# A change to a kernel

A Trainium2 kernel in raw Bass. Each change is traced through the code before it is run; then its result is given, and at the end why.

## The inputs

From the reference program:

~~~python
D_MODEL = 1024
BATCH = 1
SEQ = 256
DEPTH = 2
DEC_BATCH = 8
DEC_SEQ = 4
PAST_LEN = 1024
PAGE_SIZE = 128
N_EVEN = (DEPTH + 1) // 2
N_ODD = DEPTH // 2
HD_A = 64
D_A = D_MODEL // 2
H_A = D_A // HD_A
MOBA_BLOCK = 256
MOBA_TOPK = 3
Q_CHUNK = 16
N_BUCKETS = 32
MAX_DISTANCE = 128
C_CONV = D_MODEL // 2
CONV_W = 31
D_IN_EVEN = 3 * D_A + 2 * C_CONV
D_MIX_EVEN = D_A + C_CONV
D_GM = D_MODEL
GM_CHUNK = 128
G_C = 8
CG = D_GM // G_C
N_MEM = 256
H_X = 4
HD_X = D_MODEL // H_X
N_EXPERTS = 16
N_GROUPS = 4
EPG = N_EXPERTS // N_GROUPS
TOP_K = 2
D_FF = 512
ALPHA = (2 * DEPTH) ** 0.25
BETA = (8 * DEPTH) ** -0.25
LN_EPS = 1e-5
kernel_name = 'hybrid_moba_conv_gmlp_moe_decoder_step'
~~~

The reference program's inputs, by name, type and shape:

~~~text
x_prompt: float32 [1, 256, 1024]
x_sample: float32 [8, 4, 1024]
cache_k: float32 [1, 80, 128, 8, 64]
cache_v: float32 [1, 80, 128, 8, 64]
state_conv: float32 [1, 8, 30, 512]
cache_mem_k: float32 [2, 8, 256, 4, 256]
cache_mem_v: float32 [2, 8, 256, 4, 256]
page_table: int32 [8, 8]
mem_prompt: float32 [1, 256, 1024]
rel_bias: float32 [32, 8]
w_in_even: float32 [1, 1024, 2560]
conv_w: float32 [1, 31, 512]
conv_b: float32 [1, 512]
conv_ln_g: float32 [1, 512]
conv_ln_b: float32 [1, 512]
w_out_even: float32 [1, 1024, 1024]
w_in_odd: float32 [1, 1024, 2048]
sgu_ln_g: float32 [1, 1024]
sgu_ln_b: float32 [1, 1024]
sgu_w: float32 [1, 8, 128, 128]
sgu_b: float32 [1, 8, 128]
w_out_odd: float32 [1, 1024, 1024]
w_xq: float32 [2, 1024, 1024]
w_xkv: float32 [2, 1024, 2048]
w_xo: float32 [2, 1024, 1024]
w_router: float32 [1024, 16]
router_bias: float32 [16]
w_exp_gate: float32 [2, 16, 1024, 512]
w_exp_up: float32 [2, 16, 1024, 512]
w_exp_down: float32 [2, 16, 512, 1024]
ln_g: float32 [2, 3, 1024]
ln_b: float32 [2, 3, 1024]
~~~

## The kernel

This version passes the check below. Parts that the changes do not touch are left out, as marked.

~~~python
from contextlib import ExitStack
import numpy as np
import concourse.bass as bass
from concourse import mybir
ALU = mybir.AluOpType
ACT = mybir.ActivationFunctionType
X = mybir.AxisListType.X
F32 = mybir.dt.float32
I32 = mybir.dt.int32
P = 128
D = 1024
SEQ = 256
DB, DS = 8, 4
NTOK = SEQ + DB * DS
S0 = SEQ
DEPTH = 2
# ... lines 17 to 20 left out
CC, CW = 512, 31
NB_BUCKET, MAXDIST = 32, 128
NMEM, HX, HDX = 256, 4, 256
NE, NG, EPG, DFF = 16, 4, 4, 512
FT = D // P
ALPHA = (2 * DEPTH) ** 0.25
EPS = 1e-5
NEG = -1e30
# ... lines 29 to 38 stand in the diff
    n = np.maximum(n, 0)
    half = NB_BUCKET // 2
    nf = np.maximum(n, 1).astype(np.float32)
# ... lines 42 to 44 left out
def shape_constants():
    c = np.zeros((P, NCONST), np.float32)
    c[:, C_ID:C_ID + P] = np.eye(P)
    row = np.arange(P)
    b4, q = row // 32, row % 4
    for g in range(2):
        for b in range(DB):
            for j in range(DS):
                seen = (b == 4 * g + b4) & (j <= q)
                c[:, C_OWN + 32 * g + 4 * b + j] = np.where(seen, 0.0, NEG)
    c[:, C_IDX:C_IDX + 4] = np.arange(1, 5)
# ... lines 56 to 61 stand in the diff
        t[32 * j + bucket(n)[n >= 0], T_OH4 + np.arange(380)[n >= 0]] = 1
        k = np.arange(PAST)
        t[32 * j + bucket(PAST + j - k), T_OHS + k] = 1
# ... lines 65 to 74 stand in the diff
        u += [("K", 4 * g + b) for b in range(4)] + [("V", 4 * g + b) for b in range(4)]
    for l in range(DEPTH):
# ... lines 77 to 85 left out
def tile_order():
    t = []
    def add(stage, n, owners):
        t.extend((stage, i, owners[i % len(owners)]) for i in range(n))
# ... lines 90 to 114 left out
    for l in range(DEPTH):
# ... lines 116 to 137 left out
        for b in range(4, 8):
            add(f"xkt{l}{b}", 4, "vs")
        add(f"xspt{l}1", 1, "v")
        add(f"xo{l}", 8, "v")
# ... lines 142 to 155 stand in the diff
    return t
PTPO = [("pt", 0), ("pt", 1), ("pt", 2), ("pt", 3), ("po", 0), ("pt", 4), ("pt", 5), ("po", 1),
        ("pt", 6), ("pt", 7), ("po", 2), ("po", 3)]
XPTPO = [("xpt", 0), ("xpt", 1), ("xpo", 0), ("xpt", 2), ("xpo", 1), ("xpt", 3), ("xpo", 2), ("xpo", 3)]
# ... lines 160 to 166 stand in the diff
    UIDX = {u: i for i, u in enumerate(units)}
    tiles = tile_order()
    TIDX = {(s, i): n for n, (s, i, _) in enumerate(tiles)}
    OWNER = [o for _, _, o in tiles]
    CUM = {"v": [0], "s": [0]}
# ... lines 172 to 174 left out
    with ExitStack() as ctx:
        def sb(name, shape, dt=F32):
            return ctx.enter_context(nc.sbuf_tensor(name, shape, dt))
        def sem(name):
            return ctx.enter_context(nc.semaphore(name))
        ring = sb("ring", [P, SLOTS, UNIT])
        xT = sb("xT", [P, FT, NTOK])
        zT = sb("zT", [P, FT, NTOK])
        mixT = sb("mixT", [P, FT, NTOK])
        qT = sb("qT", [P, FT, NTOK])
# ... lines 185 to 198 stand in the diff
        psN = ctx.enter_context(nc.psum_tensor("psN", [P, 512], F32))
        psV = ctx.enter_context(nc.psum_tensor("psV", [P, 512], F32))
        def view(off, *shape):
            n = int(np.prod(shape))
            v = arena[:, off:off + n]
            if len(shape) == 2:
                return v.rearrange("p (a b) -> p a b", b=shape[1])
            if len(shape) == 3:
                return v.rearrange("p (a b c) -> p a b c", b=shape[1], c=shape[2])
            return v
        ident = cst[:, C_ID:C_ID + P]
# ... lines 210 to 218 left out
        xtok = view(7168, 3, 1024)
# ... lines 220 to 225 left out
        SBIAS = view(15160, 1024)
        OBIAS = view(16184, 2, 32)
# ... lines 228 to 233 stand in the diff
        XPTS = view(512, 2, 128)
# ... lines 235 to 238 left out
        XPT = view(10240, 2, 512)
# ... lines 240 to 251 stand in the diff
        WLD = view(12800, 8, 128)
        BSG = view(13824, 8, 128)
        WBD = arena[0:32, 14848:15104].rearrange("p (g t) -> p g t", g=8)
# ... lines 255 to 258 left out
        acc_full = sem("acc_full")
        emptied = {"v": sem("emptied_by_dve"), "s": sem("emptied_by_act")}
# ... lines 261 to 266 left out
        in_misc = sem("in_router_bias")
        in_pages = sem("in_pages")
        ones_set = sem("ones_set")
# ... lines 270 to 282 left out
        squared = sem("squared")
        std_ready = sem("std_ready")
        scaled = sem("scaled")
        x_ready = sem("x_ready")
# ... lines 287 to 292 left out
        sq_v = sem("v_squared")
        std_v = sem("v_std")
        scl_v = sem("v_scaled")
# ... lines 296 to 305 stand in the diff
        w_masked = sem("w_masked")
        mixed = sem("mixed")
        out_even = sem("out_even")
        out_mem = sem("out_mem")
# ... lines 310 to 316 stand in the diff
            eng.wait_ge(acc_full, TIDX[stage, i] + 1)
        def bank_free(pe, stage, i):
            n = TIDX[stage, i] - NACC
            if n >= 0:
                o = OWNER[n]
                pe.wait_ge(emptied[o], CUM[o][n + 1])
        def evacuated(eng, stage, i):
            n = TIDX[stage, i]
            eng.wait_ge(emptied[OWNER[n]], CUM[OWNER[n]][n + 1])
        def owned(who, stage, n):
            return [i for i in range(n) if OWNER[TIDX[stage, i]] == who]
        def slot(u):
            return ring[:, u % SLOTS, :]
# ... lines 330 to 334 left out
        def arrived(eng, u, more=0):
            eng.wait_ge(unit_in[u % SLOTS], LANDED[u] + more)
        def xr(nth):
            return 8 * (nth + 1)
        READER = {("in_even", 0): ("q", 3), ("in_even", 1): ("k", 3), ("in_even", 2): ("v", 2),
# ... lines 340 to 344 left out
        for l in range(DEPTH):
            for n in range(2):
                READER["out", l, n] = (f"o{l}", 4 * n + 3)
                READER["xq", l, n] = (f"xq{l}", 4 * n + 3)
# ... lines 349 to 362 stand in the diff
        block = ctx.enter_context(nc.Block())
        @block.sync
        def _(sp):
            sp.dma_start(xtok[:, 0:2, :], x_prompt[0].rearrange("(t p) d -> p t d", p=P)).then_inc(in_x, 16)
            sp.dma_start(xtok[0:32, 2, :], x_sample.rearrange("b s d -> (b s) d")).then_inc(in_x, 16)
            sp.dma_start(pages[:, :], page_table.rearrange("(a b) n -> a (b n)", a=1)).then_inc(in_pages, 16)
            def mat(w, n):
                return w[:, 512 * n:512 * n + 512].rearrange("(k p) n -> p k n", p=P)
            def load(u, dst8):
# ... lines 372 to 395 left out
                sp.dma_start(dst8, src).then_inc(s, 16)
            u = 0
            while u < len(units):
                if units[u][0] == "K" and units[u][1] == 0:
                    sp.wait_ge(in_pages, 16)
# ... lines 401 to 405 left out
                l = units[u][1]
                def expert_pair(i, first):
                    for j in range(6):
# ... lines 409 to 415 stand in the diff
                        sp.dma_start(slot(u + j).rearrange("p (k n) -> p k n", k=k),
                                     w[l, bass.ds(e, 1)].rearrange("a (k p) n -> p (a k) n", p=P))\
# ... lines 418 to 423 left out
        def _(pe):
            def mm(out, lhsT, rhs, first, last):
                return pe.matmul(out, lhsT, rhs, start=first, stop=last)
            def project(stage, u, rhs, j0, ready=None, cols=NTOK):
                W = slot(u).rearrange("p (k n) -> p k n", k=8)
                arrived(pe, u)
                for j in range(4):
                    bank_free(pe, stage, j0 + j)
                    for k in range(8):
                        if ready and j == 0:
# ... lines 434 to 444 stand in the diff
            for i in range(8):
                bank_free(pe, "x", i)
# ... lines 447 to 449 left out
                last.then_inc(acc_full, 1)
# ... lines 451 to 454 left out
            last.then_inc(acc_full, 1)
# ... lines 456 to 458 left out
            last.then_inc(acc_full, 1)
# ... lines 460 to 483 left out
            W = slot(2).rearrange("p (k n) -> p k n", k=8)
# ... lines 485 to 532 left out
            def sample_values(g):
# ... lines 534 to 545 left out
                for b4 in range(4):
                    b = 4 * g + b4
                    u = UIDX["V", b]
                    V = slot(u).rearrange("p (k n) -> p k n", k=8)
# ... lines 550 to 589 left out
            mean_tile("cmean", mixT[:, 4:8, :], ones_c, 4, lambda k: pe.wait_ge(conv_step, 8 * (CW - 1) + 2 * k + 2))
            mean_tile("cvar", zT, ones_c, 4, lambda k: pe.wait_ge(sq_c, 1))
            sample_values(1)
            def cross(l):
                nth = 3 * l + 1
                u0 = UIDX["xkv", l, 0]
                def mem_keys(i):
                    u = u0 + i // 2
                    W = slot(u).rearrange("p (k n) -> p k n", k=8)
                    arrived(pe, u)
                    bank_free(pe, f"mk{l}", i)
                    for c in range(2):
                        j = 2 * (i % 2) + c
                        for k in range(8):
# ... lines 604 to 617 stand in the diff
                    mem_keys(i)
                for i in range(4):
                    n, t = i // 2, i % 2
                    u = u0 + 2 + n
                    W = slot(u).rearrange("p (k n) -> p k n", k=8)
# ... lines 623 to 626 left out
                    last.then_inc(acc_full, 1)
# ... lines 628 to 665 left out
                def values(g):
# ... lines 667 to 674 left out
                    for b4 in range(4):
                        b = 4 * g + b4
                        u = UIDX["mem", l, b]
                        V = slot(u).rearrange("p (c t n) -> p c t n", c=2, n=1024)[:, 1]
# ... lines 679 to 687 left out
                for s, i in XPTPO:
# ... lines 689 to 703 left out
                    last.then_inc(acc_full, 1)
# ... lines 705 to 709 left out
                for i in range(4):
# ... lines 711 to 718 stand in the diff
                    a = min(P * t, NTOK - P)
                    for k in range(8):
                        if t == 0:
# ... lines 722 to 786 stand in the diff
                        for g in range(4):
                            last = pe.transpose(ACC("wm", i)[:, P * g:P * g + P], WLD[:, 4 * i + g, :], ident)
                        last.then_inc(acc_full, 1)
                    for i in range(6):
                        t, half = i // 2, i % 2
                        n = P if t < 2 else 32
                        bank_free(pe, "vtok", i)
                        for f in range(4):
                            if i < 2:
                                pe.wait_ge(vn_ready, 4 * half + f + 1)
                            last = pe.transpose(ACC("vtok", i)[0:n, P * f:P * f + P],
                                                vT[:, 4 * half + f, P * t:P * t + n], ident)
                        last.then_inc(acc_full, 1)
# ... lines 800 to 821 left out
            for i in range(6):
                t, half = i // 2, i % 2
# ... lines 824 to 828 left out
        def evac(eng, who, stage, n, body):
            for i in owned(who, stage, n):
                full(eng, stage, i)
                body(i, ACC(stage, i)).then_inc(emptied[who], 1)
# ... lines 833 to 840 left out
        def common(eng, who, between=lambda: None):
            copy, scale = copier(eng, who), scaler(eng, who)
# ... lines 843 to 859 left out
            return dict(
# ... lines 861 to 877 left out
                mktok=lambda l: evac(eng, who, f"mktok{l}", 4, lambda i, a: copy(
# ... lines 879 to 885 stand in the diff
                    ytok[0:rows(i // 2), i // 2, 512 * (i % 2):512 * (i % 2) + 512], a[0:rows(i // 2), :])),
            )
        def ptpo(eng, who, table, l=None):
            copy = copier(eng, who)
            for s, i in table:
                stage = s if l is None else f"{s}{l}"
# ... lines 892 to 909 left out
        def _(dve):
            steps = [0]
            def link(ins):
                steps[0] += 1
                ins.then_inc(dve_step, 1)
                dve.wait_ge(dve_step, steps[0])
            taps = [(w, f, part) for w in range(CW) for f in range(4) for part in range(2)]
            def conv_taps(n):
                for _ in range(min(n, len(taps) - done[0])):
# ... lines 919 to 922 left out
                    if w:
                        dve.wait_ge(conv_step, done[0] - 7)
                        ins = dve.scalar_tensor_tensor(out=y, in0=u, scalar=tap, in1=y, op0=ALU.mult, op1=ALU.add)
# ... lines 926 to 928 left out
                    done[0] += 1
# ... lines 930 to 936 stand in the diff
            dve.tensor_copy(parT[:, :, :], ACC("par", 0)[:, 0:112].rearrange("p (f c) -> p f c", f=8)).then_inc(emptied["v"], 1)
            full(dve, "cpar", 0)
            dve.tensor_copy(cparT[:, :, :], ACC("cpar", 0)[:, 0:136].rearrange("p (f c) -> p f c", f=4)).then_inc(emptied["v"], 1)
# ... lines 940 to 1028 left out
            def center(stage, zz, n, done, step):
                full(dve, stage, 0)
                m = ACC(stage, 0)[:, 0:NTOK].unsqueeze(1).to_broadcast([P, step, NTOK])
                for c in range(0, n, step):
                    ins = dve.tensor_tensor(zz[:, c:c + step, :], zz[:, c:c + step, :], m, ALU.subtract)
# ... lines 1034 to 1062 left out
            for l in range(DEPTH):
# ... lines 1064 to 1114 left out
                def mem_softmax(g):
                    dve.wait_ge(xk_read, 8 * l + 4 * g + 4)
                    link(dve.tensor_reduce(st[:, 64:65], psS[:, 0, 0:256], X, ALU.max))
                    dve.tensor_scalar(st[:, 65 + g:66 + g], st[:, 64:65], -1.0, None, ALU.mult).then_inc(negmax, 1)
                    dve.wait_ge(exp_done, ex + g + 1)
                    link(dve.reciprocal(st[:, 70:71], st[:, 68 + g:69 + g]))
                    dve.tensor_scalar(XP[:, g, :], XP[:, g, :], st[:, 70:71], None, ALU.mult).then_inc(probs, 1)
# ... lines 1122 to 1129 left out
                dve.tensor_copy(mixT[:, :, S0:NTOK].rearrange("p f (b q) -> p f b q", q=4),
                                psV[:, 0:256].rearrange("p (b f q) -> p f b q", b=8, f=8)).then_inc(smp_read, 1)
                residual(f"xo{l}")
                evacuated(dve, f"xo{l}", 7)
# ... lines 1134 to 1142 stand in the diff
                                       rbias[:, :].unsqueeze(1).to_broadcast([P, 3, NE]), ALU.add))
                s3 = sel.rearrange("p (g e) -> p g e", e=4)
# ... lines 1145 to 1165 left out
                link(dve.tensor_tensor(top.rearrange("p (g e) -> p g e", e=4), top.rearrange("p (g e) -> p g e", e=4),
                                       best.unsqueeze(2).to_broadcast([P, 12, 4]), ALU.mult))
# ... lines 1168 to 1203 stand in the diff
        @block.scalar
        def _(act):
            cm = common(act, "s")
            act.dma_start(cst[:, :], const).then_inc(in_const, 16)
            act.dma_start(tab, table).then_inc(in_const, 16)
            act.dma_start(prow[0:6, :], ln_g.rearrange("l k d -> (l k) d")).then_inc(in_rows, 16)
            act.dma_start(prow[6:12, :], ln_b.rearrange("l k d -> (l k) d")).then_inc(in_rows, 16)
# ... lines 1211 to 1281 left out
            for l in range(DEPTH):
# ... lines 1283 to 1308 left out
                for h in range(4):
# ... lines 1310 to 1314 left out
                    ins.then_inc(emptied["s"], 1)
                for b in range(4):
                    cm["xkt"](l, b)
                def mem_softmax(g):
                    act.wait_ge(negmax, nm + 4 + g + 1)
                    act.activation(XP[:, g, :], psS[:, 0, 0:256], ACT.Exp, bias=st[:, 65 + g:66 + g],
                                   accum_out=st[:, 68 + g:69 + g]).then_inc(exp_done, 1)
# ... lines 1322 to 1327 left out
                finish(3 * l + 1)
# ... lines 1329 to 1342 stand in the diff
        @block.gpsimd
        def _(pool):
# ... lines 1345 to 1361 left out
            for l in range(DEPTH):
# ... lines 1363 to 1372 left out
                    evacuated(pool, f"mv{l}", i), evacuated(pool, f"mktok{l}", i)
# ... lines 1374 to 1381 stand in the diff
                    pool.dma_start(WLD, sgu_w[0].rearrange("g t s -> t g s")).then_inc(g_in, 16)
                    pool.dma_start(BSG, sgu_b.rearrange("a g t -> a (g t)").to_broadcast([P, D])
# ... lines 1384 to 1401 left out
            pool.wait_ge(out_mem, 32 * DEPTH)
# ... lines 1403 to 1409 left out
def kernel(**inputs):
    import numpy as _np
    import concourse.bacc as _bacc
# ... lines 1413 to 1419 stand in the diff
        arrays[f"in_{name}"] = a
        args.append(nc.dram_tensor(f"in_{name}", a.shape, _mybir.dt.from_np(a.dtype), kind="ExternalInput").ap())
    for i, shape in enumerate(_OUTS):
        args.append(nc.dram_tensor(f"out_{i}", shape, _mybir.dt.float32, kind="ExternalOutput").ap())
# ... lines 1424 to 1426 left out
~~~

## The check

Each version is built for the chip and then run in the instruction-level simulator with its race detector on. The run must end, and the outputs must be finite and agree with the reference within bounds. A version can fail by a data race, a semaphore race, a deadlock, NaN or inf, wrong values, a read of memory that it has not written, or a refusal by the build. The simulator fills memory that was never written with NaN and refuses most reads of bytes that still belong to an earlier tile. The race detector takes semaphore waits and drains, with what follows from them, as order. Queue order serves between TensorE's matmuls and transposes, except in the row-tile case below; on another engine it does not order a compute instruction's write after an earlier compute instruction's read, whatever the distance. It also counts as data races, when nothing orders them, two engines on one PSUM bank and 32-partition quadrant, reads included; two matmuls from different row tiles of one tiling mode into one bank and quadrant; and two Pool instructions in which different Q7 cores both read or both write the same 16 partitions, the cores being counted from each operand's start partition. A wait on an engine's compute instruction covers its earlier compute instructions. Most reads of SBUF or PSUM bytes last written under another tensor's name are refused, padding included.

## Change 1, to the kernel above

~~~diff
--- before.py
+++ after.py
@@ -29,10 +29,13 @@
 MOBA = 256
 NBLK = PAST // MOBA
 SLOTS = 6
+ADDED = 2 + 8 * NE
 UNIT = 8 * 512
 NACC = 4
 C_ID, C_OWN, C_IDX, C_FIRST, C_TRI = 0, 128, 192, 196, 200
-NCONST = 216
+C_BEFORE, C_SLOT, C_ONCE = 216, 344, 664
+NCONST = 712
+CAP = 64
 T_OH4, T_OHS = 0, 380
 NTABLE = 380 + PAST + DB * DS
 def bucket(n):
@@ -56,6 +59,10 @@
     c[:, C_FIRST:C_FIRST + 4] = np.arange(4, 0, -1)
     e = np.arange(4)
     c[:, C_TRI:C_TRI + 16] = (e[None, :] < e[:, None]).astype(np.float32).reshape(-1)
+    c[:, C_BEFORE:C_BEFORE + P] = row[:, None] < row[None, :]
+    c[:, C_SLOT:C_SLOT + 320] = np.arange(320)
+    c[:, C_ONCE:C_ONCE + 48] = 1
+    c[:P - 32, C_ONCE + 32:C_ONCE + 48] = 0
     t = np.zeros((P, NTABLE), np.float32)
     for j in range(4):
         n = np.arange(380) - 252 + 128 - j
@@ -65,10 +72,7 @@
         for b in range(DB):
             for i in range(j + 1):
                 t[32 * j + bucket(np.array(j - i)), T_OHS + PAST + 4 * b + i] = 1
-    sel = np.zeros((NE, NE, P), np.float32)
-    for i in range(NE):
-        sel[i, i] = 1
-    return c, t, sel.reshape(NE, NE * P)
+    return c, t
 def unit_order():
     u = [("in_even", n) for n in (0, 1, 2, 4, 3)]
     for g in range(2):
@@ -142,14 +146,8 @@
         add(f"mean{3 * l + 1}", 1, "v")
         add(f"var{3 * l + 1}", 1, "v")
         add(f"router{l}", 1, "s")
-        add(f"combT{l}", 1, "v")
-        add(f"cb{l}", 16, "vs")
-        for e in range(NE):
-            for j in range(4):
-                t.append((f"moe{l}", 16 * e + 2 * j, "s"))
-                t.append((f"moe{l}", 16 * e + 2 * j + 1, "v"))
-            for j in range(8):
-                t.append((f"moe{l}", 16 * e + 8 + j, "v"))
+        add(f"xtok{l}", 6, "vs")
+        add(f"rank{l}", 1, "v")
         add(f"mean{3 * l + 2}", 1, "v")
         add(f"var{3 * l + 2}", 1, "v")
     add("y", 6, "vs")
@@ -160,7 +158,7 @@
 def build(nc, x_prompt, x_sample, cache_k, cache_v, state_conv, cache_mem_k, cache_mem_v, page_table,
           mem_prompt, rel_bias, w_in_even, conv_w, conv_b, conv_ln_g, conv_ln_b, w_out_even, w_in_odd,
           sgu_ln_g, sgu_ln_b, sgu_w, sgu_b, w_out_odd, w_xq, w_xkv, w_xo, w_router, router_bias,
-          w_exp_gate, w_exp_up, w_exp_down, ln_g, ln_b, const, table, selrow,
+          w_exp_gate, w_exp_up, w_exp_down, ln_g, ln_b, const, table,
           y_prompt, y_sample, new_k_prompt, new_v_prompt, new_k_sample, new_v_sample,
           new_conv_prompt, new_conv_sample, new_mem_k, new_mem_v, new_gmlp_v):
     units = unit_order()
@@ -185,14 +183,13 @@
         arena = sb("arena", [P, 17408])
         cst = sb("cst", [P, NCONST])
         ones_d = sb("ones_d", [P, P])
-        ones_c = sb("ones_c", [P, P])
         parT = sb("parT", [P, FT, 14])
         cparT = sb("cparT", [P, 4, 34])
         wrt = sb("wrt", [P, FT, NE])
         rbias = sb("rbias", [P, NE])
         rs = sb("rs", [P, NTOK])
         std = sb("std", [P, NTOK])
-        st = sb("st", [P, 256])
+        st = sb("st", [P, 112])
         pages = sb("pages", [1, DB * NPAGE], I32)
         acc = ctx.enter_context(nc.psum_tensor("acc", [P, NACC, 512], F32))
         psS = ctx.enter_context(nc.psum_tensor("psS", [P, 2, 512], F32))
@@ -228,6 +225,8 @@
         PTP = view(16248, 2, 384)
         RB4 = view(17016, 32)
         SBL = view(17048, 128)
+        ucmp = view(17048, 4, 32)
+        ones_c = view(17176, P)
         ktok = zT[:, 0:6, :].rearrange("p a b -> p (a b)")[:, 0:1536].rearrange("p (a b) -> p a b", b=512)
         memT = view(0, 8, 256)
         XP = view(0, 2, 256)
@@ -240,12 +239,25 @@
         QX = arena[:, 11264:13312].rearrange("p (b f m) -> p b f m", f=8, m=32)
         MKT = view(13312, 2, 8, 256)
         memtok = view(13312, 2, 1024)
-        CB = view(0, NE, NTOK)
-        H = view(4608, 2, 4, NTOK)
-        SG = view(6912, 2, 4, NTOK)
-        UPC = view(9216, 2, NTOK)
-        combT = arena[0:NE, 9792:9792 + NTOK]
-        SEL = arena[0:NE, 10080:10080 + NE * P].rearrange("p (e m) -> p e m", e=NE)
+        XTOK = view(0, 3, 1024)
+        XE = view(3072, 8, CAP)
+        G = view(3584, 3, CAP)
+        GW = view(3776, 3, CAP)
+        GO = view(3968, 3, CAP)
+        GWO = view(4160, 3, CAP)
+        GT = view(4352, NTOK)
+        SG = view(4640, 4, CAP)
+        H = view(4896, 4, CAP)
+        YE = view(5152, 1024)
+        RANK = view(6176, 3, 17)
+        COMB = view(6228, 3, 17)
+        MASK = view(6280, 3, NE)
+        CNT = view(6328, NE)
+        MORE = view(6344, NE)
+        SCAN = view(6360, NE)
+        ones = view(6408, P)
+        MOREI = arena[:, 6376:6392].bitcast(I32)
+        BASEI = arena[:, 6392:6408].bitcast(I32)
         RT = arena[:, 12128:12128 + 672]
         vT = view(0, 8, NTOK)
         gvtok = view(2304, 3, 1024)
@@ -296,10 +308,28 @@
         vn_ready = sem("v_ready")
         mem_in = sem("mem_in")
         qx_ready = sem("qx_ready")
-        sel_in = sem("sel_in")
         comb_ready = sem("comb_ready")
-        z_init = sem("z_init")
-        h_ready = sem("h_ready")
+        ranks_ready = sem("ranks_ready")
+        expert_used = sem("expert_used")
+        class Item:
+            def __init__(self, tag):
+                self.plain = sem(f"{tag}_plain")
+                self.onehot = sem(f"{tag}_onehot")
+                self.gathered = sem(f"{tag}_gathered")
+                self.xe_act = sem(f"{tag}_xe_act")
+                self.xe_dve = sem(f"{tag}_xe_dve")
+                self.turned = sem(f"{tag}_turned")
+                self.gt = sem(f"{tag}_gt")
+                self.gate_up = sem(f"{tag}_gate_up")
+                self.silu = sem(f"{tag}_silu")
+                self.h = sem(f"{tag}_h")
+                self.down = sem(f"{tag}_down")
+                self.y_act = sem(f"{tag}_y_act")
+                self.y_dve = sem(f"{tag}_y_dve")
+                self.spread = sem(f"{tag}_spread")
+                self.added = sem(f"{tag}_added")
+        first = Item("first")
+        more = [Item(f"more{l}") for l in range(DEPTH)]
         g_in = sem("gmlp_in")
         wbd_zero = sem("wbd_zero")
         wbd_in = sem("wbd_in")
@@ -310,7 +340,6 @@
         out_rest = sem("out_rest")
         kt_read = sem("kt_read")
         xk_read = sem("xk_read")
-        ucmp = sb("ucmp", [P, 4, 32])
         def ACC(stage, i):
             return acc[:, TIDX[stage, i] % NACC, :]
         def full(eng, stage, i):
@@ -349,14 +378,15 @@
                 READER["xo", l, n] = (f"xo{l}", 4 * n + 3)
                 READER["xkv", l, n] = (f"mk{l}", 2 * n + 1)
                 READER["xkv", l, 2 + n] = (f"mv{l}", 2 * n + 1)
-            for e in range(NE):
-                for n, t in enumerate((6, 7, 15)):
-                    READER["moe", l, 3 * e + n] = (f"moe{l}", 16 * e + t)
+            for n in range(3):
+                READER["moe", l, 3 * (NE - 1) + n] = (f"mean{3 * l + 2}", 0)
         def slot_free(sp, u):
             if u < SLOTS:
                 return
             k = units[u - SLOTS]
-            if k[0] in ("V", "mem"):
+            if k[0] == "moe" and k[2] < 3 * (NE - 1):
+                sp.wait_ge(expert_used, NE * k[1] + k[2] // 3 + 2)
+            elif k[0] in ("V", "mem"):
                 sp.wait_ge(values_used, 1 + (k[1] if k[0] == "V" else DB * (1 + k[1]) + k[2]))
             else:
                 sp.wait_ge(acc_full, TIDX[READER[k]] + 1)
@@ -409,7 +439,7 @@
                         if first:
                             slot_free(sp, u + j)
                         else:
-                            sp.wait_ge(acc_full, TIDX[READER[units[u + j]]] + 1 - 32 + 32 * i)
+                            sp.wait_ge(expert_used, NE * l + j // 3 + 2 * i)
                         e = 2 * i + j // 3
                         w = (w_exp_gate, w_exp_up, w_exp_down)[j % 3]
                         k = 8 if j % 3 < 2 else 4
@@ -434,11 +464,11 @@
                             ready(k)
                         last = mm(ACC(stage, j0 + j)[:, 0:cols], W[:, k, P * j:P * j + P], rhs[:, k, :], k == 0, k == 7)
                     last.then_inc(acc_full, 1)
-            def mean_tile(stage, zz, ones, n, ready):
+            def mean_tile(stage, zz, w1, n, ready):
                 bank_free(pe, stage, 0)
                 for k in range(n):
                     ready(k)
-                    last = mm(ACC(stage, 0)[:, 0:NTOK], ones[:, :], zz[:, k, :], k == 0, k == n - 1)
+                    last = mm(ACC(stage, 0)[:, 0:NTOK], w1, zz[:, k, :], k == 0, k == n - 1)
                 last.then_inc(acc_full, 1)
             pe.wait_ge(in_const, 32)
             pe.wait_ge(in_x, 32)
@@ -604,14 +634,14 @@
                             last = mm(ACC(f"mk{l}", i)[:, 256 * c:256 * c + 256], W[:, k, P * j:P * j + P],
                                       memT[:, k, :], k == 0, k == 7)
                     last.then_inc(acc_full, 1)
-                mean_tile(f"mean{3 * l}", zT, ones_d, 8, lambda k: evacuated(pe, f"o{l}", k))
+                mean_tile(f"mean{3 * l}", zT, ones_d[:, :], 8, lambda k: evacuated(pe, f"o{l}", k))
                 pe.wait_ge(mem_in, 16 * (l + 1))
                 for i in range(8):
                     bank_free(pe, f"memT{l}", i)
                     for t in range(2):
                         last = pe.transpose(ACC(f"memT{l}", i)[:, P * t:P * t + P], memtok[:, t, P * i:P * i + P], ident)
                     last.then_inc(acc_full, 1)
-                mean_tile(f"var{3 * l}", mixT, ones_d, 8, lambda k: pe.wait_ge(squared, 4 * 3 * l + k // 2 + 1))
+                mean_tile(f"var{3 * l}", mixT, ones_d[:, :], 8, lambda k: pe.wait_ge(squared, 4 * 3 * l + k // 2 + 1))
                 for i in range(8):
                     evacuated(pe, f"memT{l}", i)
                 for i in range(4):
@@ -711,8 +741,49 @@
                     evacuated(pe, f"xpo{l}", i)
                 for n in range(2):
                     project(f"xo{l}", UIDX["xo", l, n], mixT, 4 * n)
-                mean_tile(f"mean{nth}", zT, ones_d, 8, lambda k: evacuated(pe, f"xo{l}", k))
-                mean_tile(f"var{nth}", mixT, ones_d, 8, lambda k: pe.wait_ge(squared, 4 * nth + k // 2 + 1))
+                mean_tile(f"mean{nth}", zT, ones_d[:, :], 8, lambda k: evacuated(pe, f"xo{l}", k))
+                mean_tile(f"var{nth}", mixT, ones_d[:, :], 8, lambda k: pe.wait_ge(squared, 4 * nth + k // 2 + 1))
+            def expert_chunk(S, n, W, g, gw, zfree, started=None, ahead=0):
+                Wg, Wu, Wd, ug, uu, ud = W
+                pe.wait_ge(S.onehot, n + 1 + ahead)
+                for half in range(2):
+                    for f in range(4):
+                        for t in range(3):
+                            k = 4 * half + f
+                            last = mm(psN[:, CAP * k:CAP * k + CAP], XTOK[:, t, P * k:P * k + P], g[:, t, :], t == 0, t == 2)
+                            if started and half == 0 and f == 0 and t == 0:
+                                last.then_inc(started, 1)
+                    last.then_inc(S.gathered, 1)
+                for t in (2, 0, 1):
+                    a = min(P * t, NTOK - P)
+                    last = pe.transpose(psV[0:CAP, a:a + P], gw[:, t, :], ident)
+                last.then_inc(S.turned, 1)
+                ug()
+                for j in range(4):
+                    for half in range(2):
+                        if j == 0:
+                            pe.wait_ge(S.xe_act if half == 0 else S.xe_dve, n + 1)
+                        for c, w in enumerate((Wg, Wu)):
+                            if j == 0 and half == 0 and c == 1:
+                                uu()
+                            for k in range(4 * half, 4 * half + 4):
+                                last = mm(psS[:, c, CAP * j:CAP * j + CAP], w[:, k, P * j:P * j + P], XE[:, k, :], k == 0, k == 7)
+                            if half == 1:
+                                last.then_inc(S.gate_up, 1)
+                ud()
+                for half, ks in ((0, (0, 1, 2)), (1, (0, 1, 2)), (0, (3,)), (1, (3,))):
+                    for k in ks:
+                        if half == 0:
+                            pe.wait_ge(S.h, 4 * n + k + 1)
+                        last = mm(acc[0:CAP, half, :], H[:, k, :], Wd[:, k, 512 * half:512 * half + 512], k == 0, k == 3)
+                    if ks == (3,):
+                        last.then_inc(S.down, 1)
+                pe.wait_ge(S.gt, n + 1)
+                for m in range(8):
+                    if m % 4 == 0:
+                        pe.wait_ge(S.y_act if m == 0 else S.y_dve, n + 1)
+                    zfree(m)
+                    mm(acc[:, 2 + m % 2, 0:NTOK], YE[0:CAP, P * m:P * m + P], GT[0:CAP, :], True, True).then_inc(S.spread, 1)
             def experts(l):
                 bank_free(pe, f"router{l}", 0)
                 for t in range(3):
@@ -722,65 +793,56 @@
                             pe.wait_ge(x_ready, xr(3 * l) + k + 1)
                         last = mm(ACC(f"router{l}", 0)[:, NE * t:NE * t + NE], xT[:, k, a:a + P], wrt[:, k, :], k == 0, k == 7)
                 last.then_inc(acc_full, 1)
+                for i in range(6):
+                    t, half = i // 2, i % 2
+                    a = min(P * t, NTOK - P)
+                    bank_free(pe, f"xtok{l}", i)
+                    for f in range(4):
+                        last = pe.transpose(ACC(f"xtok{l}", i)[:, P * f:P * f + P], xT[:, 4 * half + f, a:a + P], ident)
+                    last.then_inc(acc_full, 1)
                 pe.wait_ge(comb_ready, l + 1)
-                bank_free(pe, f"combT{l}", 0)
-                for t in range(3):
-                    a = min(P * t, NTOK - P)
-                    last = pe.transpose(ACC(f"combT{l}", 0)[0:NE, a:a + P], RT[:, 16 * t:16 * t + 16], ident)
+                bank_free(pe, f"rank{l}", 0)
+                R = ACC(f"rank{l}", 0)
+                for t in range(4):
+                    for s_ in range(min(t + 1, 3)):
+                        last = mm(R[:, NE * t:NE * t + NE], cst[:, C_BEFORE:C_BEFORE + P] if s_ == t else ones,
+                                  MASK[:, s_, :], s_ == 0, s_ == min(t, 2))
                 last.then_inc(acc_full, 1)
-                pe.wait_ge(sel_in, 16 * (l + 1))
-                evacuated(pe, f"combT{l}", 0)
-                for e in range(NE):
-                    bank_free(pe, f"cb{l}", e)
-                    mm(ACC(f"cb{l}", e)[:, 0:NTOK], SEL[:, e, :], combT, True, True).then_inc(acc_full, 1)
-                for e in range(NE):
-                    evacuated(pe, f"cb{l}", e)
-                t0 = TIDX[f"moe{l}", 0]
+                for i in range(6):
+                    evacuated(pe, f"xtok{l}", i)
+                evacuated(pe, f"rank{l}", 0)
                 u0 = UIDX["moe", l, 0]
+                A = ADDED * l
                 with pe.Fori(0, NE // 2) as i:
-                    def free(n):
-                        if n < NACC:
-                            pe.wait_ge(emptied["v"], CUM["v"][t0] - (NACC - 1 - n) + 24 * i)
-                        else:
-                            o = OWNER[t0 + n - NACC]
-                            pe.wait_ge(emptied[o], CUM[o][t0 + n - NACC + 1] + (24 if o == "v" else 8) * i)
-                    def bank(n):
-                        return acc[:, (t0 + n) % NACC, 0:NTOK]
                     for e in range(2):
-                        Wg = slot(u0 + 3 * e).rearrange("p (k n) -> p k n", k=8)
-                        Wu = slot(u0 + 3 * e + 1).rearrange("p (k n) -> p k n", k=8)
-                        Wd = slot(u0 + 3 * e + 2).rearrange("p (k n) -> p k n", k=4)
-                        arrived(pe, u0 + 3 * e, 16 * i)
-                        for j in range(4):
-                            for c, W in enumerate((Wg, Wu)):
-                                n = 16 * e + 2 * j + c
-                                free(n)
-                                if j == 0 and c == 1:
-                                    arrived(pe, u0 + 3 * e + 1, 16 * i)
-                                for k in range(8):
-                                    last = mm(bank(n), W[:, k, P * j:P * j + P], xT[:, k, :], k == 0, k == 7)
-                                last.then_inc(acc_full, 1)
-                        arrived(pe, u0 + 3 * e + 2, 16 * i)
-                        for j in range(8):
-                            n = 16 * e + 8 + j
-                            free(n)
-                            for k in range(4):
-                                if j == 0:
-                                    pe.wait_ge(h_ready, 4 * NE * l + 4 * e + k + 1 + 8 * i)
-                                last = mm(bank(n), Wd[:, k, P * j:P * j + P], H[:, e, k, :], k == 0, k == 3)
-                            last.then_inc(acc_full, 1)
+                        n = 2 * i + e
+                        u = u0 + 3 * e
+                        W = [slot(u + j).rearrange("p (k n) -> p k n", k=(8, 8, 4)[j]) for j in range(3)]
+                        here = [lambda j=j: arrived(pe, u + j, 16 * i) for j in range(3)]
+                        expert_chunk(first, NE * l + n, W + here, G, GW,
+                                     lambda m: pe.wait_ge(first.added, A + 8 * n + m + 1), expert_used, l)
+                        extra = pe.value_load(MOREI[0:1, bass.ds(n, 1)], min_val=0, max_val=4)
+                        with pe.If(extra > 0):
+                            before = pe.value_load(BASEI[0:1, bass.ds(n, 1)], min_val=0, max_val=4 * NE)
+                            pe.wait_ge(first.added, A + 8 * n + 10)
+                            with pe.Fori(0, extra) as c:
+                                k = before + c
+                                nothing = [lambda: None] * 3
+                                expert_chunk(more[l], k, W + nothing, GO, GWO,
+                                             lambda m: pe.wait_ge(more[l].added, 8 * k + m - 1) if m >= 2 else None)
+                                pe.wait_ge(more[l].added, 8 * k + 8)
                 nth = 3 * l + 2
-                last_moe = 16 * NE - 8
-                mean_tile(f"mean{nth}", zT, ones_d, 8, lambda k: evacuated(pe, f"moe{l}", last_moe + k))
-                mean_tile(f"var{nth}", mixT, ones_d, 8, lambda k: pe.wait_ge(squared, 4 * nth + k // 2 + 1))
+                pe.wait_ge(first.added, A + ADDED)
+                mean_tile(f"mean{nth}", zT, ones_d[:, :], 8, lambda k: None)
+                mean_tile(f"var{nth}", mixT, ones_d[:, :], 8, lambda k: pe.wait_ge(squared, 4 * nth + k // 2 + 1))
             for l in range(DEPTH):
                 if l:
                     for n in range(2):
                         project("u", UIDX["in_odd", n], xT, 4 * n, lambda k: pe.wait_ge(x_ready, xr(2)))
                     for n in range(2):
                         project("vv", UIDX["in_odd", 2 + n], xT, 4 * n)
-                    mean_tile("vmean", vT, ones_d, 8, lambda k: evacuated(pe, "vv", k))
-                    mean_tile("vvar", mixT, ones_d, 8, lambda k: pe.wait_ge(sq_v, k // 2 + 1))
+                    mean_tile("vmean", vT, ones_d[:, :], 8, lambda k: evacuated(pe, "vv", k))
+                    mean_tile("vvar", mixT, ones_d[:, :], 8, lambda k: pe.wait_ge(sq_v, k // 2 + 1))
                     pe.wait_ge(w_masked, 1)
                     for i in range(2):
                         bank_free(pe, "wm", i)
@@ -879,7 +941,8 @@
                     mktok[:, i // 2, 512 * (i % 2):512 * (i % 2) + 512], a)),
                 xq=lambda l: evac(eng, who, f"xq{l}", 8, lambda i, a: scale(qT[:, i, :], a[:, 0:NTOK], HDX ** -0.5)),
                 xkt=xkt,
-                cb=lambda l: evac(eng, who, f"cb{l}", 16, lambda i, a: copy(CB[:, i, :], a[:, 0:NTOK])),
+                xtok=lambda l: evac(eng, who, f"xtok{l}", 6, lambda i, a: copy(
+                    XTOK[:, i // 2, 512 * (i % 2):512 * (i % 2) + 512], a)),
                 vtok=lambda: evac(eng, who, "vtok", 6, lambda i, a: copy(
                     gvtok[0:rows(i // 2), i // 2, 512 * (i % 2):512 * (i % 2) + 512], a[0:rows(i // 2), :])),
                 y=lambda: evac(eng, who, "y", 6, lambda i, a: copy(
@@ -930,7 +993,7 @@
             done = [0]
             cm = common(dve, "v", lambda: conv_taps(8))
             dve.memset(ones_d[:, :], 1.0 / D).then_inc(ones_set, 1)
-            dve.memset(ones_c[:, :], 1.0 / CC).then_inc(ones_set, 1)
+            dve.memset(ones_c, 1.0 / CC).then_inc(ones_set, 1)
             dve.memset(RB4, 0.0).then_inc(rb_zero, 1)
             cm["x"]()
             full(dve, "par", 0)
@@ -1134,9 +1197,9 @@
                 center(f"mean{3 * l + 1}", zT, 8, centered, 2)
                 normalise(3 * l + 1)
                 evacuated(dve, f"router{l}", 0)
+                dve.wait_ge(in_misc, 16)
                 sc, sel, cmp_ = RT[:, 48:96], RT[:, 96:144], RT[:, 144:336]
                 eq = RT[:, 336:528]
-                comb = RT[:, 0:48]
                 top, gsc, v, best = RT[:, 528:576], RT[:, 576:588], RT[:, 588:600], RT[:, 600:612]
                 mx, tmp = RT[:, 612:615], RT[:, 616:664]
                 link(dve.tensor_tensor(sel.rearrange("p (t e) -> p t e", t=3), sc.rearrange("p (t e) -> p t e", t=3),
@@ -1168,36 +1231,64 @@
                 link(dve.tensor_tensor(tmp, sc, top, ALU.mult))
                 link(dve.tensor_reduce(mx, tmp.rearrange("p (t e) -> p t e", t=3), X, ALU.add))
                 link(dve.reciprocal(mx, mx))
-                dve.tensor_tensor(comb.rearrange("p (t e) -> p t e", t=3), tmp.rearrange("p (t e) -> p t e", t=3),
-                                  mx.unsqueeze(2).to_broadcast([P, 3, NE]), ALU.mult).then_inc(comb_ready, 1)
-                dve.wait_ge(x_ready, xr(3 * l + 1))
-                dve.tensor_scalar(zT[:, :, :], xT[:, :, :], ALPHA, None, ALU.mult).then_inc(z_init, 1)
-                evac(dve, "v", f"combT{l}", 1, lambda i, a: dve.tensor_copy(combT, a[0:NE, 0:NTOK]))
-                cm["cb"](l)
-                dve.wait_ge(z_init, l + 1)
-                for i in owned("s", f"cb{l}", 16):
-                    evacuated(dve, f"cb{l}", i)
-                for i in owned("v", f"cb{l}", 16):
-                    evacuated(dve, f"cb{l}", i)
-                t0 = TIDX[f"moe{l}", 0]
-                v0 = CUM["v"][t0]
+                dve.wait_ge(out_mem, 32 * (l + 1))
+                once = cst[:, C_ONCE:C_ONCE + 48].rearrange("p (t e) -> p t e", t=3)
+                link(dve.memset(ones, 1.0))
+                dve.tensor_tensor(MASK, top.rearrange("p (t e) -> p t e", t=3), once, ALU.mult).then_inc(comb_ready, 1)
+                dve.memset(RANK[:, :, NE:], 0.0)
+                dve.memset(COMB[:, :, NE:], 0.0)
+                dve.tensor_tensor(COMB[:, :, 0:NE], tmp.rearrange("p (t e) -> p t e", t=3),
+                                  mx.unsqueeze(2).to_broadcast([P, 3, NE]), ALU.mult)
+                cm["xtok"](l)
+                for half in range(2):
+                    dve.tensor_scalar(zT[:, 4 * half:4 * half + 4, :], xT[:, 4 * half:4 * half + 4, :], ALPHA, None, ALU.mult)\
+                        .then_inc(first.added, 1)
+                full(dve, f"rank{l}", 0)
+                R = ACC(f"rank{l}", 0)
+                dve.wait_ge(comb_ready, l + 1)
+                link(dve.tensor_copy(CNT, R[:, 48:64]))
+                link(dve.scalar_tensor_tensor(out=RANK[:, :, 0:NE], in0=R[:, 0:48].rearrange("p (t e) -> p t e", t=3), scalar=1.0,
+                                              in1=MASK, op0=ALU.add, op1=ALU.mult))
+                link(dve.tensor_scalar(RANK[:, :, 0:NE], RANK[:, :, 0:NE], -1.0, None, ALU.add))
+                link(dve.tensor_scalar(MORE, CNT, CAP + 0.5, None, ALU.is_gt))
+                for c in range(2, 5):
+                    link(dve.scalar_tensor_tensor(out=MORE, in0=CNT, scalar=CAP * c + 0.5, in1=MORE, op0=ALU.is_gt, op1=ALU.add))
+                link(dve.tensor_tensor_scan(SCAN, ones[:, 0:NE], MORE, 0.0, ALU.mult, ALU.add))
+                link(dve.tensor_tensor(SCAN, SCAN, MORE, ALU.subtract))
+                dve.tensor_copy(MOREI, MORE)
+                dve.tensor_copy(BASEI, SCAN).then_inc(ranks_ready, 1)
+                def chunk(S, n, between):
+                    dve.wait_ge(S.gathered, 2 * n + 2)
+                    dve.tensor_copy(XE[:, 4:8, :], psN[:, 4 * CAP:8 * CAP].rearrange("p (f m) -> p f m", f=4)).then_inc(S.xe_dve, 1)
+                    for j in range(4):
+                        dve.wait_ge(S.gate_up, 8 * n + 2 * j + 2)
+                        dve.wait_ge(S.silu, 4 * n + j + 1)
+                        dve.tensor_tensor(H[:, j, :], SG[:, j, :], psS[:, 1, CAP * j:CAP * j + CAP], ALU.mult).then_inc(S.h, 1)
+                    between()
+                    dve.wait_ge(S.down, 2 * n + 2)
+                    dve.tensor_copy(YE[0:CAP, 512:1024], acc[0:CAP, 1, :]).then_inc(S.y_dve, 1)
+                    for m in range(8):
+                        dve.wait_ge(S.spread, 8 * n + m + 1)
+                        dve.tensor_tensor(zT[:, m, :], zT[:, m, :], acc[:, 2 + m % 2, 0:NTOK], ALU.add).then_inc(S.added, 1)
+                def onehot_pair(S, n, g, gw, e, slots):
+                    w = [P, 3, CAP]
+                    dve.tensor_tensor(g, slots.unsqueeze(1).to_broadcast(w),
+                                      RANK[:, :, bass.ds(e, 1)].to_broadcast(w), ALU.is_equal).then_inc(S.plain, 1)
+                    dve.wait_ge(S.plain, n + 1)
+                    dve.tensor_tensor(gw, g, COMB[:, :, bass.ds(e, 1)].to_broadcast(w), ALU.mult).then_inc(S.onehot, 1)
+                dve.wait_ge(ranks_ready, l + 1)
+                onehot_pair(first, (NE + 1) * l, G, GW, 0, cst[:, C_SLOT:C_SLOT + CAP])
                 with dve.Fori(0, NE // 2) as i:
                     for e in range(2):
-                        for j in range(4):
-                            n = 16 * e + 2 * j + 1
-                            dve.wait_ge(acc_full, t0 + n + 1 + 32 * i)
-                            dve.tensor_tensor(UPC[:, j % 2, :], acc[:, (t0 + n) % NACC, 0:NTOK],
-                                              CB[:, bass.ds(2 * i + e, 1), :].rearrange("p a n -> p (a n)"), ALU.mult)\
-                                .then_inc(emptied["v"], 1)
-                            dve.wait_ge(emptied["v"], v0 + 12 * e + j + 1 + 24 * i)
-                            dve.wait_ge(emptied["s"], CUM["s"][t0] + 4 * e + j + 1 + 8 * i)
-                            dve.tensor_tensor(H[:, e, j, :], UPC[:, j % 2, :], SG[:, e, j, :], ALU.mult).then_inc(h_ready, 1)
-                        for j in range(8):
-                            n = 16 * e + 8 + j
-                            dve.wait_ge(acc_full, t0 + n + 1 + 32 * i)
-                            dve.tensor_tensor(zT[:, j, :], zT[:, j, :], acc[:, (t0 + n) % NACC, 0:NTOK], ALU.add)\
-                                .then_inc(emptied["v"], 1)
-                evacuated(dve, f"moe{l}", 16 * NE - 1)
+                        n = 2 * i + e
+                        chunk(first, NE * l + n, lambda: onehot_pair(first, (NE + 1) * l + n + 1, G, GW, n + 1, cst[:, C_SLOT:C_SLOT + CAP]))
+                        extra = dve.value_load(MOREI[0:1, bass.ds(n, 1)], min_val=0, max_val=4)
+                        with dve.If(extra > 0):
+                            before = dve.value_load(BASEI[0:1, bass.ds(n, 1)], min_val=0, max_val=4 * NE)
+                            with dve.Fori(0, extra) as c:
+                                onehot_pair(more[l], before + c, GO, GWO, n, cst[:, bass.ds(C_SLOT + CAP + CAP * c, CAP)])
+                                chunk(more[l], before + c, lambda: None)
+                dve.wait_ge(first.added, ADDED * (l + 1))
                 center(f"mean{3 * l + 2}", zT, 8, centered, 2)
                 normalise(3 * l + 2)
             cm["y"]()
@@ -1329,14 +1420,27 @@
                 full(act, f"router{l}", 0)
                 act.activation(RT[:, 48:96], ACC(f"router{l}", 0)[:, 0:48], ACT.Sigmoid)\
                     .then_inc(emptied["s"], 1)
-                cm["cb"](l)
-                t0 = TIDX[f"moe{l}", 0]
+                cm["xtok"](l)
+                def chunk(S, n):
+                    act.wait_ge(S.gathered, 2 * n + 1)
+                    act.activation(XE[:, 0:4, :], psN[:, 0:4 * CAP].rearrange("p (f m) -> p f m", f=4), ACT.Copy).then_inc(S.xe_act, 1)
+                    act.wait_ge(S.turned, n + 1)
+                    act.activation(GT[0:CAP, :], psV[0:CAP, 0:NTOK], ACT.Copy).then_inc(S.gt, 1)
+                    for j in range(4):
+                        act.wait_ge(S.gate_up, 8 * n + 2 * j + 1)
+                        act.activation(SG[:, j, :], psS[:, 0, CAP * j:CAP * j + CAP], ACT.Silu).then_inc(S.silu, 1)
+                    act.wait_ge(S.down, 2 * n + 1)
+                    act.activation(YE[0:CAP, 0:512], acc[0:CAP, 0, :], ACT.Copy).then_inc(S.y_act, 1)
+                act.wait_ge(ranks_ready, l + 1)
                 with act.Fori(0, NE // 2) as i:
                     for e in range(2):
-                        for j in range(4):
-                            n = 16 * e + 2 * j
-                            act.wait_ge(acc_full, t0 + n + 1 + 32 * i)
-                            act.activation(SG[:, e, j, :], acc[:, (t0 + n) % NACC, 0:NTOK], ACT.Silu).then_inc(emptied["s"], 1)
+                        n = 2 * i + e
+                        chunk(first, NE * l + n)
+                        extra = act.value_load(MOREI[0:1, bass.ds(n, 1)], min_val=0, max_val=4)
+                        with act.If(extra > 0):
+                            before = act.value_load(BASEI[0:1, bass.ds(n, 1)], min_val=0, max_val=4 * NE)
+                            with act.Fori(0, extra) as c:
+                                chunk(more[l], before + c)
                 squares(3 * l + 2)
                 finish(3 * l + 2)
             cm["y"]()
@@ -1374,8 +1478,6 @@
                 pool.dma_start(new_mem_v[l, 0].rearrange("(t p) h d -> p t (h d)", p=P), mvtok).then_inc(out_mem, 16)
                 pool.dma_start(new_mem_k[l, 0].rearrange("(t p) h d -> p t (h d)", p=P), mktok).then_inc(out_mem, 16)
                 pool.wait_ge(smp_read, 3 + l)
-                pool.wait_ge(out_mem, 32 * (l + 1))
-                pool.dma_start(SEL, selrow.rearrange("a (e m) -> a e m", e=NE)).then_inc(sel_in, 16)
                 if l == 0:
                     pool.memset(WBD, 0.0).then_inc(wbd_zero, 1)
                     pool.wait_ge(wbd_zero, 1)
@@ -1413,7 +1515,7 @@
     from concourse import mybir as _mybir
     from concourse.bass_utils import run_bass_kernel_spmd as _run
     nc = _bacc.Bacc("TRN2", target_bir_lowering=False, num_devices=1)
-    consts = dict(zip(("const", "table", "selrow"), shape_constants()))
+    consts = dict(zip(("const", "table"), shape_constants()))
     arrays, args = {}, []
     for name in _INS + list(consts):
         a = _np.ascontiguousarray(inputs[name] if name in inputs else consts[name])
~~~

### Trace

1. The diff, hunk by hunk.
- Constants: `ADDED = 2 + 8 * NE` = 130, `CAP = 64`, `NCONST` 216 to 712, with new columns `C_BEFORE`, `C_SLOT`, `C_ONCE`. `selrow` is dropped.
- `tile_order`: `combT`, `cb` and `moe` tiles leave; `xtok{l}` (6, "vs") and `rank{l}` (1, "v") enter.
- SBUF: `ones_c` and `ucmp` become arena views, and `st` shrinks to 112.
- Arena views for experts are replaced (`XTOK` to `ones`, columns 0 to 6536).
- Semaphores: `ranks_ready`, `expert_used`, three `Item` sets of 15; `sel_in`, `z_init` and `h_ready` leave.
- Ring release: `slot_free` and `expert_pair` use `expert_used`.
- PE: `mean_tile` argument, `expert_chunk`, new `experts`, which uses psN, psV, psS and acc banks 0 to 3.
- DVE: mask, rank, counts, one-hots, `chunk`. ACT: `xtok` and `chunk`. Pool: the `SEL` load and its `out_mem` wait leave.

2. Space. The total lies near the limit, so it is added in bytes per partition. ring 98304, four feature tensors 4 x 9216 = 36864, arena 69632: 204800. cst 2848, ones_d 512, parT 448, cparT 544, wrt 512, rbias 64, rs 1152, std 1152, st 448, pages 256: 7936. Together 212736. The Trainium skill's page on SBUF gives about 208 KiB usable, which is 212992. It fits. PSUM holds acc 4, psS 2, psN 1 and psV 1 banks, 8 in all.

3. Moved views. `ones_c` takes 17176 to 17304 and `ucmp` 17048 to 17176. Does anything overwrite `ones_c` before `cvar`? `MKT` spans 13312 to 17408, but it is filled from the `xkt` tiles, which PE issues after `cvar`, and their evacuation waits on `acc_full`. `ucmp` lies on the same columns as `SBL`; the lines that use either are left out, so that overlap is not judged.

4. Rank arithmetic. lhsT `C_BEFORE[s, m] = s < m` gives the number of earlier chosen tokens. For t = 0 one matmul runs with start and stop; for t = 2, s_ = 0 and 1 use `ones` and s_ = 2 uses `C_BEFORE`; for t = 3 all three use `ones` and give the count in columns 48 to 63. Tile 2 starts at token 160, and `C_ONCE` zeroes its rows 0 to 95, which are tokens 160 to 255. Unchosen entries become (R + 1) x 0 - 1 = -1 and match no slot. `MORE` counts the thresholds 64.5, 128.5, 192.5 and 256.5, at most 4. The values hold.

5. Removed `sel_in` chain. It kept `cb` evacuations behind `out_mem`. DVE now has `dve.wait_ge(out_mem, 32 * (l + 1))`. ACT writes `xtok` 1 and 3 (columns 512 to 1024 and 1536 to 2048) with no such wait. For i = 5, `bank_free` at i = 4 already required `xtok` 0 from DVE, which follows the wait. Whether the output staging covers the two earlier ranges lies in lines left out (235 to 238).

6. Tile accounting of the new stages. For `xtok`, `evac` attaches `.then_inc(emptied[who], 1)` to each body, three on DVE and three on ACT, matching owners "vs". For `router`, ACT keeps its `emptied["s"]` increment. For `rank{l}` the owner is "v", so one `emptied["v"]` increment is owed. PE fills it and does `last.then_inc(acc_full, 1)`. DVE consumes it with:
`full(dve, f"rank{l}", 0)`
`link(dve.tensor_copy(CNT, R[:, 48:64]))`
`link(dve.scalar_tensor_tensor(out=RANK[:, :, 0:NE], in0=R[:, 0:48]...`
`link` adds only `ins.then_inc(dve_step, 1)`. The following links do the same, `MOREI` carries no increment, and `BASEI` carries `ranks_ready`. No `emptied["v"]` increment appears in this block.

7. Is that increment awaited? PE runs `evacuated(pe, f"rank{l}", 0)` before the expert loop, that is `pe.wait_ge(emptied[o], CUM[o][n + 1])` with o = "v". Let C be the DVE count through `xtok` 4. Since `OWNER` comes from `tile_order()`, a cumulative count by owner gives C + 1 for `rank`. The removed code paid the corresponding debt with `evac(dve, "v", f"combT{l}", 1, ...)`. The filling loop of `CUM` is left out, but the diff does not change it, and it must count owners for `evacuated` to work on every other tile. After `xtok` 4, the printed DVE stream has no `emptied["v"]` increment until `center(f"mean{3 * l + 2}")`.

8. Can DVE reach that later increment? At l = 0, DVE issues `onehot_pair`, then in `chunk(first, 0, ...)` waits `S.gathered` >= 2. Only `last.then_inc(S.gathered, 1)` in PE's `expert_chunk` supplies it. PE is held before `expert_chunk` at C + 1. ACT waits for `S.gathered` >= 1 too. `emptied_by_dve` is raised only by DVE, so no third engine can free PE. The engines form a cycle at layer 0 on every schedule, with every input.

9. Remaining counts, briefly. One-hots: PE at expert n of layer l waits 17l + n + 1, and DVE has made 17l + n + 1 pairs by then. `zfree(m)` waits A + 8n + m + 1; the use of bank 2 + m % 2 two steps back ends at A + 2 + 8n + (m - 1), the same number; n = 0, m = 0 needs A + 1, supplied by the first half of the `zT` scaling; n = 15, m = 7 needs A + 128 against a total of 130. The read of `zT[:, m, :]` by a later add is ordered through `spread`, since PE's wait covers the previous expert's add of m.

10. Ring release. `started` raises `expert_used` at the first matmul of expert e to e + 1, so expert e - 1 is finished. Freeing expert e needs e + 2: `NE * k[1] + k[2] // 3 + 2`. In the loop, pair i replaces expert 2(i - 1) + j // 3, giving 2i + j // 3, as written. For expert 15 the reader is `mean`. These close.

11. Weighing. The certain fault is the missing evacuation increment for `rank{l}`: PE waits for a DVE count that DVE cannot give before PE moves on. It is met at the first MoE layer. The overlaps of steps 3 and 5 are only possible and rest on lines left out. The forecast is that the run stops with PE, DVE and ACT waiting on each other.

Verdict before the run: it deadlocks (chance of passing: 4 in 100).

### Result

The version deadlocked.

~~~text
DeadlockException: Deadlock detected!
simulate(): machine quiescent with 7 timeline(s) still parked — deadlock:
  Core 0: PE waits for DVE, DVE waits for PE.
  The program has branches, so an instruction said to be still to come may never run.
  Core 0: PE is stuck at I-4444 (RegisterMove, just before kernel.py:456): emptied_by_dve (Sem108) is 133 and must be >= 134. DVE I-8871 (TensorTensor, kernel.py:1096) would add 1, but comes 161 instructions after I-8453, where DVE is stuck; 76 more instructions would add to it.
  Core 0: DVE is stuck at I-8453 (TensorCopy, kernel.py:1262): first_gathered (Sem152) is 0 and must be >= 2. PE I-4464 (Matmult, kernel.py:456) would add 1, but comes 14 instructions after I-4444, where PE is stuck; 7 more instructions would add to it.
  Core 0: ACT is stuck at I-10089 (Activation, kernel.py:1426): first_gathered (Sem152) is 0 and must be >= 1. PE I-4464 (Matmult, kernel.py:456) would add 1, but comes 14 instructions after I-4444, where PE is stuck; 7 more instructions would add to it.
  Core 0: PL is stuck at I-10912 (EventSemaphore, just before kernel.py:1469): emptied_by_dve (Sem108) is 133 and must be >= 143. DVE I-8871 (TensorTensor, kernel.py:1096) would add 1, but comes 161 instructions after I-8453, where DVE is stuck; 76 more instructions would add to it.
  Core 0: SP is stuck at I-11211 (FusedRegOps, just before kernel.py:446): expert_used (Sem149) is 0 and must be >= 2. PE I-4453 (Matmult, kernel.py:456) would add 1, but comes 3 instructions after I-4444, where PE is stuck; 3 more instructions would add to it.
~~~

## Trying a fix

Steps 6 to 8 found it: PE at 133 needs `emptied_by_dve` 134, the unpaid `rank{l}` increment; `first_gathered` 0 then holds DVE and ACT. The free `MOREI` copy can pay it: every earlier `link` has waited, so both reads of `R` are over.

~~~diff
--- before.py
+++ after.py
@@ -1256,5 +1256,5 @@
                 link(dve.tensor_tensor_scan(SCAN, ones[:, 0:NE], MORE, 0.0, ALU.mult, ALU.add))
                 link(dve.tensor_tensor(SCAN, SCAN, MORE, ALU.subtract))
-                dve.tensor_copy(MOREI, MORE)
+                dve.tensor_copy(MOREI, MORE).then_inc(emptied["v"], 1)
                 dve.tensor_copy(BASEI, SCAN).then_inc(ranks_ready, 1)
                 def chunk(S, n, between):
~~~

The increment makes the count 134 before DVE waits for `gathered`, once per layer, so the first cycle opens and later tile counts agree again. A second fault may now show: `chunk` on ACT and DVE reads halves of `psN` and columns of `psS` while PE may write the next columns of the same bank and quadrants, and ACT and DVE may read `psN` together. That hazard weighs more than the patched line. Chance of passing: 32 in 100.

The patched version failed with a data race.

~~~text
PsumBankConflict: PSUM bank conflict (core 0): Activation READ(psN) and the earlier PE WRITE(psN) both use PSUM bank 6, partitions 0-31, and nothing orders them: the earlier instruction is PE instruction #1807 and engine Activation is only synchronized with PE instructions through #1798. Two engines may not access one 2048-byte PSUM bank within the same 32-partition quadrant at the same time, reads included and whether or not their bytes overlap (here partitions 0-127 on PE and 0-127 on Activation): the bank is one single-ported RAM per partition and the hardware does not arbitrate. On trn2 the NEFF runs to completion and NRT reports TRAINIUM_NC_ERROR_TYPE_PSUM_COLLISION (NRT_EXEC_COMPLETED_WITH_ERR, code 1004), a colliding read can return corrupted data and a colliding Activation or DVE write is mostly dropped; measured for every pairing of a PE write, an Activation read or write and a DVE read or write in one block, clean across quadrants and across banks. Order the two with a semaphore wait, or put them on different banks. (neuron-cc's scheduler fences such pairs, in a pass concou
~~~

### A second try, on top of the first

The first fault is gone; one that it hid now shows. At `gathered` 2n + 1, ACT reads `psN` while PE fills the second half of the same bank. Behind it DVE would read that bank beside ACT. `psS` has the same slip: after `gate_up` for j, ACT reads bank 0 and DVE bank 1 while PE writes columns of j + 1 into both. Change 1 ordered columns, not banks. Each reader needs the bank's last PE write: `gathered` 2n + 2, `gate_up` 8n + 7 for ACT and 8n + 8 for DVE. DVE must also follow `xe_act` on `psN`. Waits suffice because no bank is spare. `psV`, read after `turned`, `acc` 0 and 1, read after their own `down`, and `acc` 2 and 3, freed by `added`, already close.

~~~diff
--- before.py
+++ after.py
@@ -1260,7 +1260,8 @@
                 def chunk(S, n, between):
                     dve.wait_ge(S.gathered, 2 * n + 2)
+                    dve.wait_ge(S.xe_act, n + 1)
                     dve.tensor_copy(XE[:, 4:8, :], psN[:, 4 * CAP:8 * CAP].rearrange("p (f m) -> p f m", f=4)).then_inc(S.xe_dve, 1)
                     for j in range(4):
-                        dve.wait_ge(S.gate_up, 8 * n + 2 * j + 2)
+                        dve.wait_ge(S.gate_up, 8 * n + 8)
                         dve.wait_ge(S.silu, 4 * n + j + 1)
                         dve.tensor_tensor(H[:, j, :], SG[:, j, :], psS[:, 1, CAP * j:CAP * j + CAP], ALU.mult).then_inc(S.h, 1)
@@ -1423,10 +1424,10 @@
                 cm["xtok"](l)
                 def chunk(S, n):
-                    act.wait_ge(S.gathered, 2 * n + 1)
+                    act.wait_ge(S.gathered, 2 * n + 2)
                     act.activation(XE[:, 0:4, :], psN[:, 0:4 * CAP].rearrange("p (f m) -> p f m", f=4), ACT.Copy).then_inc(S.xe_act, 1)
                     act.wait_ge(S.turned, n + 1)
                     act.activation(GT[0:CAP, :], psV[0:CAP, 0:NTOK], ACT.Copy).then_inc(S.gt, 1)
                     for j in range(4):
-                        act.wait_ge(S.gate_up, 8 * n + 2 * j + 1)
+                        act.wait_ge(S.gate_up, 8 * n + 7)
                         act.activation(SG[:, j, :], psS[:, 0, CAP * j:CAP * j + CAP], ACT.Silu).then_inc(S.silu, 1)
                     act.wait_ge(S.down, 2 * n + 1)
~~~

PE waits for `xe_act` and `xe_dve` only after both gathers, and for `h` only after all eight `gate_up` increments, so the later waits form no cycle. Its next writes to `psN` and `psS` follow those waits, so the banks are free by then. Left are faults that neither run has reached: the overflow branches, layer 1, and arena overlaps in left-out lines. They are the main risk. Chance of passing: 77 in 100.

The patched version passed the check.

The patched version passed, so no fault is left that this check finds with its inputs; it was not run on a chip. The first try's run shows only the `psN` pair; the `xe_act` wait and the two `psS` waits were not tested alone. The patch cures both faults. It gives up the overlap of the `SG` and `H` steps for j with PE's later projections. PE waiting before its writes for j + 1 would also order `psS`. The second try's reason, that no bank is spare, does not hold: all eight banks are allocated, but `acc` banks 0 and 1 are idle during the gathers, since PE has by then waited for their reads. The waits suffice because they put each read after PE's last write to its bank, and DVE's read of `psN` after ACT's.

## Why change 1 failed

The rule is that a tile's owner owes one `emptied` increment for every tile in `tile_order`, no earlier than its last read. It comes from the code. Before the change `evac` paid it for `combT{l}`; `link` raises only `dve_step`.

The second rule is the check's: two engines may not be in one PSUM bank and quadrant at once, reads included, whatever the columns. The Trainium skill's page on PSUM gives the same rule for the chip. A semaphore raised after part of a bank is written therefore does not make a read safe when PE can go on to write the same bank and quadrant without waiting for that read. Before the change the expert outputs went through `acc`, where each tile had a bank to itself while in use, and the waits on `acc_full` and on the `emptied` semaphores passed it whole between PE and its owner.

A chip would be harmed by either fault, though this was not run. An unsatisfiable semaphore wait hangs a kernel, by the Trainium skill's page on debugging hangs, and a collision ends the run with an error and can give wrong data.

The trace in hindsight. The forecast was right. Steps 6 to 8 decided it and hold. Step 7 relied on the left-out filling of `CUM`. Steps 3 and 5 left overlaps open behind left-out lines; the patched version keeps those views and waits and passed, so the check found no fault in them with its inputs. One omission: step 1 listed psN and psS, but no step tested whether two engines can be in one of their banks at once; step 9 tested only acc banks 2 and 3. The first try's run showed the race on psN. The one on psS follows by the same rule from the `gate_up` waits as change 1 wrote them, and no run reported it.

To carry over. When a change adds a tile to a hand-kept ownership list, find the one instruction of the owner that increments its `emptied` semaphore, especially where a chaining helper such as `link` has taken the place of the usual `evac`. Where it fills a PSUM bank in parts, check for each quadrant that a reader on another engine either enters after the writer's last part or is waited for before the next part, and that two engines that read the bank are ordered too.
